# A change to a kernel

A Trainium2 kernel in Tile for eight cores. Each change is traced through the code before it is run; then its result is given, and at the end why.

## The inputs

From the reference program:

~~~python
D_MODEL = 1024
BATCH = 1
SEQ = 1024
DEPTH = 1
A_WIDTH = D_MODEL // 2
A_HEAD = 64
A_HEADS = A_WIDTH // A_HEAD
A_DECAY_RANK = 64
A_ICLR_RANK = 64
A_GATE_RANK = 128
GN_EPS = 64e-5
B_WIDTH = D_MODEL // 2
B_BLOCKS = 8
B_BLOCK = B_WIDTH // B_BLOCKS
CONV_WIDTH = 4
LRU_C = 8.0
IN_COLS = 3 * A_WIDTH + 2 * B_WIDTH + 2 * D_MODEL
N_GROUPS = 4
EXPERTS_PER_GROUP = 8
N_EXPERTS = N_GROUPS * EXPERTS_PER_GROUP
TOP_K = 2
D_EXPERT = 256
EPS = 1e-6
kernel_name = 'hybrid_rwkv7_rglru_hmoe_adaln'
~~~

The reference program's inputs, by name, type and shape, before any split over the cores:

~~~text
x: bfloat16 [1, 1024, 1024]
c: bfloat16 [1, 1024]
w_ada: bfloat16 [1, 1024, 6144]
b_ada: bfloat16 [1, 6144]
g_mix: bfloat16 [1, 1024]
w_in: bfloat16 [1, 1024, 4608]
mu_rkv: bfloat16 [1, 1536]
mu_wag: bfloat16 [1, 3, 1024]
w0: bfloat16 [1, 512]
w1: bfloat16 [1, 1024, 64]
w2: bfloat16 [1, 64, 512]
a0: bfloat16 [1, 512]
a1: bfloat16 [1, 1024, 64]
a2: bfloat16 [1, 64, 512]
g1: bfloat16 [1, 1024, 128]
g2: bfloat16 [1, 128, 512]
k_k: bfloat16 [1, 512]
k_a: bfloat16 [1, 512]
r_k: bfloat16 [1, 8, 64]
lnx_g: bfloat16 [1, 512]
lnx_b: bfloat16 [1, 512]
conv_w: bfloat16 [1, 4, 1, 512]
conv_b: bfloat16 [1, 512]
w_rgate: bfloat16 [1, 8, 64, 64]
b_rgate: bfloat16 [1, 512]
w_igate: bfloat16 [1, 8, 64, 64]
b_igate: bfloat16 [1, 512]
lam: bfloat16 [1, 512]
p_a: bfloat16 [1, 512, 1024]
p_b: bfloat16 [1, 512, 1024]
w_out: bfloat16 [1, 1024, 1024]
g_ffn: bfloat16 [1, 1024]
w_rg: bfloat16 [1, 1024, 4]
b_rg: bfloat16 [1, 4]
w_re: bfloat16 [1, 1024, 32]
b_re: bfloat16 [1, 32]
w1e: bfloat16 [1, 32, 1024, 256]
w3e: bfloat16 [1, 32, 1024, 256]
w2e: bfloat16 [1, 32, 256, 1024]
g_final: bfloat16 [1024]
w_ada_f: bfloat16 [1024, 2048]
b_ada_f: bfloat16 [2048]
~~~

## The kernel

This version passes the check below. Parts that the changes do not touch are left out, as marked.

~~~python
import math
from concourse import mybir
import concourse.bass as bass
from concourse.libnrt import PhysicalAddress
from concourse.replica_groups import get_dma_mask_from_physical, logical_to_physical_core_id
from concourse.kernels.custom_comms.mesh import tile_mesh_alltoall_device, tile_mesh_allgather_device
A = mybir.AluOpType
F = mybir.ActivationFunctionType
BF = mybir.dt.bfloat16
F32 = mybir.dt.float32
I32 = mybir.dt.int32
U32 = mybir.dt.uint32
ALLC = ("core_a", "core_b", "hbm")
G8 = [list(range(8))]
CW = 0.5 * math.exp(-0.5)
OFFS = {'Aak': 0,
 'Arb': 159776,
 'Ark': 161824,
 'Bt': 170016,
 'FT': 184352,
 'Gs': 143360,
 'H8': 88576,
 'Kt': 172064,
 'Lh': 32768,
 'M': 141312,
 'N': 141312,
 'No32': 145408,
 'No64': 147456,
 'Nt': 143360,
 'Pa': 192544,
 'Pb': 163872,
 'Pi': 63584,
 'Pm': 149504,
 'Psi': 145408,
 'Q0': 192544,
 'Q1': 196640,
 'Q2': 163872,
 'Qt0': 194592,
 'Qt1': 198688,
 'Qt2': 143360,
 'R': 28736,
 'Ro': 30816,
 'Sc': 61536,
 'St': 81920,
 'T1': 163872,
 'T1t': 165920,
 'T2': 200736,
 'T3': 165920,
 'T4': 186400,
 'T5': 194592,
 'T5t': 196640,
 'T6t': 165920,
 'Tt2': 141312,
 'Tt3': 184352,
 'Tt4': 188448,
 'Vt': 167968,
 'W': 86528,
 'X': 137216,
 'Y': 151584,
 'Y0': 157728,
 'ar': 133120,
 'av': 186400,
 'b16': 135168,
 'b1hl': 129184,
 'b2row': 36864,
 'b32': 135424,
 'bb': 18464,
 'bias': 211104,
 'blk': 207008,
 'bon': 133120,
 'bq': 188448,
 'brf': 210336,
 'brt': 18464,
 'bt0': 54112,
 'bt1': 54624,
 'bt_': 20512,
 'btmp': 28992,
 'bu0': 54368,
 'bu1': 54880,
 'c4': 44032,
 'ca': 37216,
 'cen': 208032,
 'chl': 174112,
 'csum': 38912,
 'cur': 45088,
 'cv': 210752,
 'cwa': 43008,
 'cws': 50240,
 'cwt': 44288,
 'cwv': 44160,
 'cx': 31808,
 'dg': 76896,
 'dl': 16416,
 'eg': 36864,
 'eid': 38912,
 'eidi': 50304,
 'eps': 211072,
 'ev': 16384,
 'fo0': 38912,
 'fo1': 39936,
 'fs': 102400,
 'fsq': 30720,
 'g1row': 133120,
 'g2row': 32768,
 'g2s': 135808,
 'gat': 153632,
 'gb': 151584,
 'gbn': 141312,
 'gbs': 33184,
 'gc': 36960,
 'ge': 36864,
 'gf': 33152,
 'gg': 135168,
 'gl': 155680,
 'gq': 32896,
 'h2b': 40960,
 'h2t': 32768,
 'hb': 202784,
 'heT0': 49152,
 'heT1': 49664,
 'hhl': 129024,
 'hin': 211200,
 'ho': 24608,
 'id2': 209376,
 'idb': 208864,
 'idf': 206496,
 'idx': 50176,
 'io11': 210944,
 'io128': 207520,
 'io20': 210848,
 'j128': 210496,
 'jofs': 211168,
 'k2': 155680,
 'kf': 16416,
 'kkn': 57440,
 'kt_': 16416,
 'la': 30784,
 'lane': 35968,
 'lg': 16416,
 'lm': 44032,
 'lnb': 143360,
 'lnk': 55392,
 'lp': 57440,
 'lt': 40960,
 'lv': 86016,
 'lw': 53344,
 'lwF': 53344,
 'm01': 133120,
 'm018': 210624,
 'm1g': 55136,
 'm1s': 53600,
 'm1t': 53632,
 'm2g': 210144,
 'm2s': 65536,
 'm2t': 4096,
 'm4': 44288,
 'mNb': 137984,
 'mT32': 138496,
 'mT64': 138752,
 'mTR': 137216,
 'mTb': 138240,
 'mg': 81920,
 'mhalf': 129088,
 'mhl': 90112,
 'minc': 137728,
 'mix': 122880,
 'mk': 126976,
 'mlow': 53600,
 'mod1': 129024,
 'mod2': 143872,
 'mt': 143360,
 'mup': 53856,
 'nid': 81024,
 'oh': 32768,
 'onesb': 209632,
 'onesf': 205984,
 'pab': 32768,
 'rbias': 126976,
 'rcv': 0,
 'rkk': 163872,
 'rs0': 129216,
 'rstd': 129248,
 'rt': 44416,
 'rv': 34816,
 's1': 129152,
 's2row': 38912,
 'sc_': 32768,
 'sdat': 35712,
 'sfrow': 36864,
 'sge': 32896,
 'sh01': 126976,
 'sh10': 83968,
 'shrow': 34816,
 'slot': 33024,
 'sq2': 98304,
 'sqd': 122880,
 'sqk': 53344,
 'sqs': 118784,
 'ss': 129120,
 'ssum': 35712,
 'sv': 2048,
 't8': 44480,
 'ta': 59488,
 'tg': 114688,
 'th0': 47104,
 'th1': 48128,
 'th_c': 37184,
 'thr': 211136,
 'ti': 184352,
 'tile_f': 36000,
 'tl': 31872,
 'tmq0': 61536,
 'tmq1': 16416,
 'tmq2': 2048,
 'toh': 35520,
 'tr': 0,
 'ustr': 209888,
 'v1a': 53344,
 'v1b': 209120,
 'v1t': 208544,
 'v1u': 88064,
 'v2': 81792,
 'v2d': 28736,
 'vals': 35904,
 'vc': 36896,
 'vct': 37152,
 'vid': 211008,
 'w13': 0,
 'w2a': 65536,
 'w2s': 135680,
 'wa1': 32800,
 'wa2': 32800,
 'wgc0': 81920,
 'wgc1': 90112,
 'wgc2': 98304,
 'wgc3': 106496,
 'whi': 66656,
 'win': 61536,
 'wl': 114688,
 'wlo': 71776,
 'wout': 49152,
 'wrf': 204832,
 'wrg': 81536,
 'wrs': 141312,
 'wrt': 22560,
 'x1T': 32768,
 'x1t': 94208,
 'xT': 0,
 'x_sb': 16416,
 'xc': 59488,
 'xc2': 24608,
 'xch': 26656,
 'xg0': 174112,
 'xg1': 176160,
 'xg2': 178208,
 'xg3': 180256,
 'xg4': 182304,
 'xgT0': 38912,
 'xgT1': 40960,
 'xm0': 20512,
 'xm1': 76896,
 'xm2': 114688,
 'xo': 28736,
 'xown': 190496,
 'ya': 88064,
 'yb': 159776,
 'yc': 81920,
 'yrv': 122880,
 'ysd': 137216,
 'ysq': 161824,
 'yt0': 43008,
 'yt1': 45056,
 'zer': 157728}
def input_shard_spec():
    c1 = (None, ALLC)
    return {
        "w0": c1, "a0": c1, "k_k": c1, "k_a": c1, "r_k": (None, ALLC, None), "lnx_g": c1, "lnx_b": c1,
        "conv_w": (None, None, None, ALLC), "conv_b": c1, "b_rgate": c1, "b_igate": c1, "lam": c1,
        "w2": (None, None, ALLC), "a2": (None, None, ALLC), "g2": (None, None, ALLC),
        "w_rgate": (None, ALLC, None, None), "w_igate": (None, ALLC, None, None),
    }
def kernel(tc, ins, outs):
    nc = tc.nc
    V, S, PE, PL, SY = nc.vector, nc.scalar, nc.tensor, nc.gpsimd, nc.sync
    pid = nc.partition_id()
    ins = {k: v[:] for k, v in ins.items()}
    outs = [o[:] for o in outs]
    with tc.sbuf_pool(name="sb", bufs=1) as sb, tc.psum_pool(name="ps", bufs=8) as pp:
        def T(name, shape, dt=F32):
            return sb.tile(shape, dt, name=name, tag=name, offset=OFFS[name])
        ps_n = [0]
        def PS(dt=F32):
            ps_n[0] += 1
            return pp.tile([128, 512 if dt == F32 else 1024], dt, name="ps%d" % ps_n[0], tag="ps")
        H = [slice(0, 64), slice(64, 128)]
        mm = PE.matmul
        with tc.manual_schedule():
            row = lambda ap: ap.flatten().rearrange("(r c) -> r c", c=128)
            off = {}
            def vec_tile(name, src, eng):
                o = 0
                t = T(name, [sum(k for _, k in src), 128], BF)
                for n, k in src:
                    off[n] = (name, o)
                    eng.dma_start(out=t[o:o + k, :], in_=row(ins[n]))
                    o += k
                return t
            vc = vec_tile("vc", [("c", 8)], SY)
            wa1 = T("wa1", [128, 8, 256], BF)
            wada = ins["w_ada"][0].rearrange("(k p) c -> p k c", p=128)
            S.dma_start(out=wa1[:], in_=wada[:, :, bass.ds(pid * 256, 256)])
            x_sb = T("x_sb", [128, 8, 1024], BF)
            def xload(i):
                SY.dma_start(out=x_sb[:, 2 * i:2 * i + 2, :], in_=ins["x"][0, i * 256:(i + 1) * 256, :].rearrange("(a p) d -> p a d", p=128))
            xload(0)
            v1a = vec_tile("v1a", [("g_mix", 8), ("b_ada", 48), ("mu_wag", 24)], SY)
            xload(1)
            m1s = T("m1s", [128, 2])
# ... lines 319 to 321 left out
            def late_loads():
                gate = nc.dram_tensor("gate_m1", [128, 2], F32)
                SY.dma_start(out=gate[:], in_=m1s[:])
                for q in (0, 1):
                    SY.dma_start(out=win[:, :, q, :], in_=wv[:, :, bass.ds(pid * 64 + 512 * q, 64)])
                xload(2)
                xload(3)
                for n, lo, hi in (("w1", 0, 64), ("a1", 64, 128), ("g1", 128, 256)):
                    SY.dma_start(out=wl[:, :, lo:hi], in_=ins[n][0].rearrange("(k p) c -> p k c", p=128))
                for q in (3, 2, 4):
                    SY.dma_start(out=win[:, :, q, :], in_=wv[:, :, bass.ds(pid * 64 + 512 * q, 64)])
            onesf = T("onesf", [128, 128])
            PL.memset(onesf[:], 1.0)
            idf = T("idf", [128, 128])
            PL.affine_select(idf[:], onesf[:], [[-1, 128]], A.is_equal, 0.0, base=0, channel_multiplier=1)
            mhalf = T("mhalf", [128, 8])
            V.memset(mhalf[:], -0.5)
            eps = T("eps", [128, 4])
            V.memset(eps[:, 0:1], 1e-12)
# ... lines 341 to 350 left out
            V.tensor_copy(idb[:], idf[:])
            mk = T("mk", [128, 1024], BF)
            PL.memset(mk[:], 1.0)
            PL.memset(mk[:, 0:1], 0.0)
            pv = PS(BF)
            PE.transpose(pv[:, 0:8], vc[:], idb[0:8, 0:8])
            vct = T("vct", [128, 8])
            V.tensor_copy(vct[:], pv[:, 0:8])
            VCA = lambda n, lo, hi: (v1t if off[n][0] == "v1a" else v1u)[:, off[n][1] + lo:off[n][1] + hi]
            VC = lambda n, j=0: VCA(n, 8 * j, 8 * j + 8)
            th_c = T("th_c", [128, 8])
            S.activation(th_c[:], vct[:], F.Tanh, scale=0.5)
            ca = T("ca", [128, 8])
            V.scalar_tensor_tensor(ca[:], th_c[:], 1.0, vct[:], A.add, A.mult)
            V.tensor_scalar(ca[:], ca[:], 0.5, None, A.mult)
            chl = T("chl", [128, 8, 2], BF)
            V.tensor_copy(chl[:, :, 0], ca[:])
            V.tensor_tensor(chl[:, :, 1], ca[:], chl[:, :, 0], A.subtract)
            def xtrans(i):
                pt = PS(BF)
                for k in range(8):
                    PE.transpose(pt[:, k * 128:(k + 1) * 128], x_sb[:, i, k * 128:(k + 1) * 128], idb[:])
                V.tensor_copy(xT[:, :, 1 + i * 128:1 + (i + 1) * 128], pt[:].rearrange("p (k c) -> p k c", k=8))
            ss = T("ss", [128, 8])
            sqs = T("sqs", [128, 1024])
            sqd = T("sqd", [128, 1024])
            def xsq(i, eng):
                if eng is S:
                    S.activation(sqs[:], x_sb[:, i, :], F.Square, accum_out=ss[:, i:i + 1])
                else:
                    V.scalar_tensor_tensor(sqd[:], x_sb[:, i, :], 1.0, x_sb[:, i, :], A.mult, A.mult, accum_out=ss[:, i:i + 1])
            xsq(0, S)
            xsq(1, S)
# ... lines 384 to 393 left out
            m1g = T("m1g", [128, 8, 2])
            tile_mesh_allgather_device(tc, m1g[:], m1s[:], "R P F -> S P R F", replica_groups=G8)
            late_loads()
            v2 = T("v2", [18, 64], BF)
# ... lines 398 to 410 left out
            for h in H:
                SY.dma_start(out=wrg[h, 0, :], in_=ins["w_rgate"][0, 0])
                SY.dma_start(out=wrg[h, 1, :], in_=ins["w_igate"][0, 0])
            w2s = T("w2s", [128, 64], BF)
            SY.dma_start(out=w2s[0:64, :], in_=ins["w2"][0])
            SY.dma_start(out=w2s[64:128, :], in_=ins["a2"][0])
            g2s = T("g2s", [128, 64], BF)
            SY.dma_start(out=g2s[:], in_=ins["g2"][0])
            v1b = vec_tile("v1b", [("g_ffn", 8), ("g_final", 8), ("b_ada_f", 16)], SY)
            wgc = [T("wgc%d" % b, [128, 8, 512], BF) for b in range(4)]
# ... lines 421 to 429 left out
            mup = T("mup", [128, 64])
            minc = T("minc", [128, 64])
            for h in range(2):
                PL.affine_select(mlow[H[h], :], onesf[H[h], 0:64], [[-1, 64]], A.is_gt, 0.0, base=0, channel_multiplier=1)
                PL.affine_select(mup[H[h], :], onesf[H[h], 0:64], [[1, 64]], A.is_gt, 0.0, base=0, channel_multiplier=-1)
                PL.affine_select(minc[H[h], :], onesf[H[h], 0:64], [[1, 64]], A.is_ge, 0.0, base=0, channel_multiplier=-1)
            b16 = T("b16", [128, 4, 16])
            b32 = T("b32", [128, 2, 32])
            for h in range(2):
                t1 = T("bt%d" % h, [128, 4, 16])
                PL.affine_select(t1[H[h], :, :], onesf[H[h], 0:64].rearrange("p (a b) -> p a b", a=4), [[-16, 4], [0, 16]], A.is_ge, 0.0, base=0, channel_multiplier=1)
                PL.affine_select(b16[H[h], :, :], t1[H[h], :, :], [[16, 4], [0, 16]], A.is_ge, 0.0, base=15, channel_multiplier=-1)
                t2 = T("bu%d" % h, [128, 2, 32])
                PL.affine_select(t2[H[h], :, :], onesf[H[h], 0:64].rearrange("p (a b) -> p a b", a=2), [[-32, 2], [0, 32]], A.is_ge, 0.0, base=0, channel_multiplier=1)
                PL.affine_select(b32[H[h], :, :], t2[H[h], :, :], [[32, 2], [0, 32]], A.is_ge, 0.0, base=31, channel_multiplier=-1)
            b16f = b16[:].rearrange("p a b -> p (a b)")
            b32f = b32[:].rearrange("p a b -> p (a b)")
            mNb = T("mNb", [128, 64])
            mTb = T("mTb", [128, 64])
            mT32 = T("mT32", [128, 64])
            mT64 = T("mT64", [128, 64])
            mTR = T("mTR", [128, 2, 64])
            m01 = T("m01", [128, 8, 64])
            PL.memset(m01[:], 1.0)
            PL.memset(m01[:, :, 0:1], 0.0)
            pv1 = PS(BF)
            PE.transpose(pv1[:, 0:80], v1a[:], idb[0:80, 0:80])
# ... lines 457 to 462 left out
            V.tensor_copy(id2[64:128, :], idf[64:128, 64:128])
            V.scalar_tensor_tensor(mNb[:], mlow[:], -1.0, b16f, A.mult, A.mult)
            V.scalar_tensor_tensor(mTb[:], mup[:], -1.0, b16f, A.mult, A.mult)
            V.scalar_tensor_tensor(mT32[:], mup[:], -1.0, b32f, A.mult, A.mult)
            V.scalar_tensor_tensor(mT64[:], mup[:], -1.0, mT32[:], A.mult, A.subtract)
            V.tensor_tensor(mT32[:], mT32[:], mTb[:], A.subtract)
            V.tensor_scalar(mTR[:, 0, :], mup[:], -1.0, None, A.mult)
            V.tensor_copy(mTR[:, 1, :], minc[:])
            mod1 = T("mod1", [128, 16])
            V.tensor_tensor(mod1[:], m1g[:].rearrange("p r f -> p (r f)"), VCA("b_ada", 0, 16), A.add)
            b1 = mod1[:, 0:8]
            s1 = T("s1", [128, 8])
            V.scalar_tensor_tensor(s1[:], mod1[:, 8:16], 1.0, VC("g_mix"), A.add, A.mult)
            b1hl = T("b1hl", [128, 8, 2], BF)
            V.tensor_copy(b1hl[:, :, 0], b1)
            V.tensor_tensor(b1hl[:, :, 1], b1, b1hl[:, :, 0], A.subtract)
            whi = T("whi", [128, 8, 320], BF)
            wlo = T("wlo", [128, 8, 320], BF)
            def wscale(k, lo, hi):
                wk = win[:, k, lo:hi, :].rearrange("p q c -> p (q c)")
                S.activation(whi[:, k, lo * 64:hi * 64], wk, F.Copy, scale=s1[:, k:k + 1])
                V.scalar_tensor_tensor(wlo[:, k, lo * 64:hi * 64], wk, s1[:, k:k + 1], whi[:, k, lo * 64:hi * 64], A.mult, A.subtract)
            for k in range(4):
                wscale(k, 0, 2)
# ... lines 487 to 490 left out
            def project(q):
                pq = PS()
                n = 0
                for k in range(8):
                    for w in (whi, wlo):
                        for h in range(2):
                            mm(pq[H[h], :], w[:, k, q * 64:(q + 1) * 64], xT[:, k, 1 + h * 512:1 + (h + 1) * 512], start=n == 0, stop=n == 15)
                        n += 1
                return pq
            def evict(q, pq):
                V.tensor_tensor(cur[:, q, 4:516], pq[:], R[:], A.mult)
                S.activation(cur[:, q, 4:516], cur[:, q, 4:516], F.Identity, bias=bias[:, q:q + 1])
                V.tensor_copy(cur[64:128, q, 0:4], cur[0:64, q, 512:516])
# ... lines 504 to 507 left out
            xsq(7, V)
            lwF = T("lwF", [128, 8, 256])
            PL.tensor_copy(lwF[:, :, 0:128], wl[:, :, 0:128])
            PL.tensor_copy(lwF[:, :, 128:256], wl[:, :, 128:256])
            rs0 = T("rs0", [128, 8])
            V.tensor_scalar(rs0[:], ss[:], 1.0 / 1024, 1e-6, A.mult, A.add)
            rstd = T("rstd", [128, 8])
            PL.tensor_tensor(rstd[:], rs0[:], mhalf[:], A.pow)
            for k in range(8):
                wscale(k, 2, 5)
            for i in range(8):
                if i % 2:
                    S.activation(dg[:, 1 + i * 128:1 + (i + 1) * 128], idf[:], F.Copy, scale=rstd[:, i:i + 1])
                else:
                    V.tensor_scalar(dg[:, 1 + i * 128:1 + (i + 1) * 128], idf[:], rstd[:, i:i + 1], None, A.mult)
            pR = PS()
            for i in range(8):
                mm(pR[H[i // 4], (i % 4) * 128:(i % 4 + 1) * 128], onesf[:, 0:64], dg[:, 1 + i * 128:1 + (i + 1) * 128], start=True, stop=True)
            pRo = PS()
            mm(pRo[:, 0:129], onesf[:], dg[:, bass.ds(pid * 128, 129)], start=True, stop=True)
            pq0 = project(0)
            xo = T("xo", [128, 8, 129], BF)
            V.tensor_copy(xo[:], xT[:, :, bass.ds(pid * 128, 129)])
            Ro = T("Ro", [128, 129])
            V.tensor_copy(Ro[:], pRo[:, 0:129])
            ho = T("ho", [128, 8, 129])
            V.tensor_tensor(ho[:], xo[:], Ro[:].unsqueeze(1).to_broadcast([128, 8, 129]), A.mult)
            for k in range(8):
                if k % 2:
                    S.activation(ho[:, k, :], ho[:, k, :], F.Identity, scale=s1[:, k:k + 1], bias=mod1[:, k:k + 1])
                else:
                    V.tensor_scalar(ho[:, k, :], ho[:, k, :], s1[:, k:k + 1], mod1[:, k:k + 1], A.mult, A.add)
            V.tensor_tensor(ho[:, :, 0], ho[:, :, 0], mk[:, bass.ds(pid * 128, 1)].to_broadcast([128, 8]), A.mult)
            dl = T("dl", [128, 8, 128])
            V.tensor_tensor(dl[:], ho[:, :, 0:128], ho[:, :, 1:129], A.subtract)
            xm = [T("xm%d" % j, [128, 8, 128]) for j in range(3)]
            for k in range(8):
                for j in range(2):
                    V.scalar_tensor_tensor(xm[j][:, k, :], dl[:, k, :], VC("mu_wag", j)[:, k:k + 1], ho[:, k, 1:129], A.mult, A.add)
            PL.tensor_tensor(xm[2][:], dl[:], VC("mu_wag", 2).unsqueeze(2).to_broadcast([128, 8, 128]), A.mult)
            PL.tensor_tensor(xm[2][:], xm[2][:], ho[:, :, 1:129], A.add)
            pb = PS()
            for q in range(5):
                for h in range(2):
                    for k in range(8):
                        mm(pb[H[h], 2 * q:2 * q + 2], win[:, k, q, :], b1hl[:, k, :], start=k == 0, stop=k == 7)
            bt = T("btmp", [128, 10])
            V.tensor_copy(bt[:], pb[:, 0:10])
            bias = T("bias", [128, 5])
            bv = bt[:].rearrange("p (a b) -> p a b", b=2)
            V.tensor_tensor(bias[:], bv[:, :, 0], bv[:, :, 1], A.add)
            v2d = T("v2d", [18, 128], BF)
            V.tensor_copy(v2d[:, 0:64], v2[:])
            V.tensor_copy(v2d[:, 64:128], v2[:])
            pv2 = PS(BF)
            PE.transpose(pv2[:, 0:18], v2d[:], idb[0:18, 0:18])
            cv = T("cv", [128, 18])
            V.tensor_copy(cv[:], pv2[:, 0:18])
            CV = lambda n, j=0: cv[:, c2[n] + j:c2[n] + j + 1]
            cx = T("cx", [128, 16])
            V.tensor_scalar(cx[:, 0:3], cv[:, c2["mu"]:c2["mu"] + 3], -1.0, 1.0, A.mult, A.add)
            V.tensor_scalar(cx[:, 3:5], cv[:, c2["w0"]:c2["w0"] + 2], 0.5, None, A.mult)
            V.tensor_scalar(cx[:, 5:6], CV("k_a"), 0.5, None, A.mult)
            V.tensor_scalar(cx[:, 6:7], CV("k_a"), -0.5, 1.0, A.mult, A.add)
            V.tensor_scalar(cx[:, 7:9], cv[:, c2["b_rgate"]:c2["b_rgate"] + 2], 0.5, None, A.mult)
            tl = T("tl", [128, 4])
            V.tensor_scalar(tl[:, 3:4], CV("lam"), -1.0, 0.0, A.mult, A.max)
            R = T("R", [128, 512])
            V.tensor_copy(R[:], pR[:])
            pL = PS()
            for k in range(8):
                for j in range(2):
                    mm(pL[H[j], 0:128], lwF[:, k, H[j]], xm[j][:, k, :], start=k == 0, stop=k == 7)
            for k in range(8):
                mm(pL[:, 128:256], lwF[:, k, 128:256], xm[2][:, k, :], start=k == 0, stop=k == 7)
            pq3 = project(3)
            mix = T("mix", [128, 3, 512])
            rr_, kk_, vv_ = mix[:, 0, :], mix[:, 1, :], mix[:, 2, :]
            def mixq(q):
                tmq = T("tmq%d" % q, [128, 512])
                S.activation(tmq[:], cur[:, q, 4:516], F.Copy, scale=cx[:, q:q + 1])
                V.scalar_tensor_tensor(mix[:, q, :], cur[:, q, 3:515], CV("mu", q), tmq[:], A.mult, A.add)
            evict(1, pq1)
            evict(0, pq0)
            mixq(1)
            mixq(0)
            la = T("la", [128, 2, 128])
            S.activation(la[0:64, 0, :], pL[0:64, 0:128], F.Tanh)
            V.tensor_copy(la[64:128, 0, :], pL[64:128, 0:128])
            S.activation(la[:, 1, :], pL[:, 128:256], F.Tanh, scale=0.5)
            V.tensor_scalar(la[:, 1, :], la[:, 1, :], 0.5, 0.5, A.mult, A.add)
            lp = T("lp", [128, 2, 2, 128], BF)
            V.tensor_copy(lp[:, 0], la[:])
            V.tensor_tensor(lp[:, 1], la[:], lp[:, 0], A.subtract)
            lg = T("lg", [128, 8, 512], BF)
            tile_mesh_allgather_device(tc, lg[:], lp[:].rearrange("p a b c -> p (a b c)"), "R P F -> S P R F", replica_groups=G8)
            lgv = lg[:].rearrange("p r (a b c) -> p r a b c", a=2, b=2)
            sqk = T("sqk", [128, 512])
            S.activation(sqk[:], kk_, F.Square, scale=CV("k_k"))
            S.activation(tl[:, 0:1], CV("lam"), F.Abs)
            S.preload_act_table_set("natural_log_exp_and_others")
            S.activation(tl[:, 1:2], tl[:, 0:1], F.Exp, scale=-1.0)
            S.activation(tl[:, 2:3], tl[:, 1:2], F.Ln, bias=1.0)
            V.tensor_tensor(cx[:, 9:10], tl[:, 2:3], tl[:, 3:4], A.add)
            V.tensor_scalar(cx[:, 9:10], cx[:, 9:10], 4.0, None, A.mult)
            hhl = T("hhl", [128, 2, 8, 128], BF)
            V.tensor_copy(hhl[:, 0], ho[:, :, 1:129])
            V.tensor_tensor(hhl[:, 1], ho[:, :, 1:129], hhl[:, 0], A.subtract)
            pkk = PS()
            mm(pkk[:], blk[:], sqk[:], start=True, stop=True)
            lnk = T("lnk", [128, 512])
            S.activation(lnk[:], pkk[:], F.Ln, bias=eps[:, 0:1])
            S.activation(lnk[:], lnk[:], F.Exp, scale=-0.5)
            S.preload_act_table_set("exp_and_others")
            kkn = T("kkn", [128, 512])
            V.scalar_tensor_tensor(kkn[:], kk_, CV("k_k"), lnk[:], A.mult, A.mult)
            pq2 = project(2)
            evict(3, pq3)
            xc = T("xc", [128, 512])
            xc2 = T("xc2", [128, 512])
            V.tensor_scalar(xc[:], cur[:, 3, 4:516], CV("conv", 3), CV("conv_b"), A.mult, A.add)
            V.scalar_tensor_tensor(xc2[:], cur[:, 3, 3:515], CV("conv", 2), xc[:], A.mult, A.add)
            V.scalar_tensor_tensor(xc[:], cur[:, 3, 2:514], CV("conv", 1), xc2[:], A.mult, A.add)
            V.scalar_tensor_tensor(xc2[:], cur[:, 3, 1:513], CV("conv", 0), xc[:], A.mult, A.add)
            xch = T("xch", [128, 2, 512], BF)
            S.copy(xch[:, 0, :], xc2[:])
            V.tensor_tensor(xch[:, 1, :], xc2[:], xch[:, 0, :], A.subtract)
            tg = T("tg", [128, 16, 128])
            def gate_units():
                for b in range(4):
                    pgt = PS()
                    for j in range(4):
                        n = 0
                        for k in range(8):
                            for l in range(2):
                                mm(pgt[:, j * 128:(j + 1) * 128], wgc[b][:, k, j * 128:(j + 1) * 128], hhl[:, l, k, :], start=n == 0, stop=n == 15)
                                n += 1
                                if n % 4 == 0:
                                    gdone[b] = (pgt, b * 16 + j * 4 + n // 4)
                                    yield
            gdone = {}
            gu = gate_units()
            def fill(n):
                for _ in range(n):
                    next(gu, None)
            def gate_tanh(b):
                S.activation(tg[:, b * 4:b * 4 + 4, :].rearrange("p a t -> p (a t)"), gdone[b][0][:], F.Tanh, scale=0.5)
            pz, pa, pgg = PS(), PS(), PS()
            for h in range(2):
                for l in range(2):
                    rr = slice(h * 4, h * 4 + 4)
                    mm(pz[H[h], :], w2s[0:64, :], lgv[0:64, rr, l, 0, :], start=l == 0, stop=l == 1)
            for h in range(2):
                for l in range(2):
                    rr = slice(h * 4, h * 4 + 4)
                    mm(pa[H[h], :], w2s[64:128, :], lgv[64:128, rr, l, 0, :], start=l == 0, stop=l == 1)
                    mm(pgg[H[h], :], g2s[:], lgv[:, rr, l, 1, :], start=l == 0, stop=l == 1)
            pq4 = project(4)
            lw = T("lw", [128, 8, 64])
            fl = lambda t: t[:].rearrange("p c t -> p (c t)")
            S.activation(fl(lw), pz[:], F.Tanh, scale=0.5, bias=cx[:, 3:4])
            ta = T("ta", [128, 512])
            S.activation(ta[:], pa[:], F.Tanh, scale=0.5, bias=cx[:, 4:5])
            V.tensor_scalar(lw[:], lw[:], 1.0, None, A.add)
            Sc = T("Sc", [128, 8, 64])
            V.tensor_tensor_scan(fl(Sc), m01[:].rearrange("p c t -> p (c t)"), fl(lw), 0.0, A.mult, A.add)
            Pm = T("Pm", [128, 8, 65])
            V.memset(Pm[:, :, 0:1], 1.0)
            Pi = T("Pi", [128, 8, 64])
            S.activation(Pi[:], Sc[:], F.Exp, scale=CW)
            S.activation(Pm[:, :, 1:65], Sc[:], F.Exp, scale=-CW)
            gat = T("gat", [128, 512])
            S.copy(gat[:], pgg[:])
            c8 = lambda ap: ap.rearrange("p (c t) -> p c t", c=8)
            kf = T("kf", [128, 512])
            PL.tensor_scalar(kf[:], ta[:], cx[:, 5:6], cx[:, 6:7], A.mult, A.add)
            k2 = T("k2", [128, 512])
            PL.tensor_tensor(k2[:], kk_, kf[:], A.mult)
            bb = T("bb", [128, 512])
            V.scalar_tensor_tensor(bb[:], ta[:], 1.0, kkn[:], A.add, A.mult)
            bt_ = T("bt_", [128, 8, 64])
            V.scalar_tensor_tensor(bt_[:], c8(bb[:]), 0.5, Pi[:], A.mult, A.mult)
            ar = T("ar", [128, 8, 2, 64])
            V.tensor_tensor(ar[:, :, 0, :], c8(kkn[:]), Pm[:, :, 0:64], A.mult)
            V.tensor_tensor(ar[:, :, 1, :], c8(rr_), Pm[:, :, 1:65], A.mult)
            kt_ = T("kt_", [128, 8, 64])
            V.tensor_tensor(kt_[:], c8(k2[:]), Pi[:], A.mult)
            wrt = T("wrt", [128, 8, 36], BF)
            SY.dma_start(out=wrt[:, :, 0:4], in_=ins["w_rg"][0].rearrange("(k p) c -> p k c", p=128))
            SY.dma_start(out=wrt[:, :, 4:36], in_=ins["w_re"][0].rearrange("(k p) c -> p k c", p=128))
            brt = T("brt", [1, 36], BF)
            SY.dma_start(out=brt[:, 0:4], in_=ins["b_rg"])
            SY.dma_start(out=brt[:, 4:36], in_=ins["b_re"])
            hall = nc.dram_tensor("hall", [1024, 1024], BF)
            ybuf = nc.dram_tensor("ybuf", [1024, 1024], BF)
            zer = T("zer", [128, 1024], BF)
            def prod(width, lhs, rhs):
                nb = (8 * width) // 512
                ts = [PS() for _ in range(nb)]
                per = 512 // width
                for c in range(8):
                    for h in range(2):
                        mm(ts[c // per][H[h], (c % per) * width:(c % per + 1) * width], lhs(c, h), rhs(c, h), start=True, stop=True)
                return ts
            bt_l = lambda c, h: bt_[H[h], c, :]
            kt_l = lambda c, h: kt_[H[h], c, :]
            ar_l = lambda c, h: ar[H[h], c, :, :].rearrange("p a t -> p (a t)")
            a_l = lambda c, h: ar[H[h], c, 0, :]
            idh = lambda c, h: idf[H[h], H[h]]
            nidh = lambda c, h: nid[H[h], H[h]]
            m8 = lambda m: m[:].unsqueeze(1).to_broadcast([128, 8, 64])
            p8 = lambda p: p[:].rearrange("p (c t) -> p c t", c=8)
            sq = lambda t: (lambda c, h: t[H[h], c, :])
            pN = prod(64, a_l, bt_l)[0]
            N = T("N", [128, 8, 64])
            V.tensor_tensor(N[:], p8(pN), m8(mNb), A.mult)
            pTR = prod(128, bt_l, ar_l)
            Nt = T("Nt", [128, 8, 64])
# ... lines 726 to 729 left out
            Ark = T("Ark", [128, 8, 64])
            m4 = lambda m: m[:].unsqueeze(1).to_broadcast([128, 4, 64])
            for b in range(2):
                p4 = pTR[b][:].rearrange("p (c a t) -> p c a t", c=4, a=2)
                V.tensor_tensor(Nt[:, b * 4:b * 4 + 4, :], p4[:, :, 0, :], m4(mTb), A.mult)
                V.tensor_tensor(No32[:, b * 4:b * 4 + 4, :], p4[:, :, 0, :], m4(mT32), A.mult)
                V.tensor_tensor(No64[:, b * 4:b * 4 + 4, :], p4[:, :, 0, :], m4(mT64), A.mult)
                V.tensor_tensor(Arb[:, b * 4:b * 4 + 4, :], p4[:, :, 1, :], m4(minc), A.mult)
            T1 = T("T1", [128, 8, 64])
            T1t = T("T1t", [128, 8, 64])
            V.tensor_tensor(T1[:], N[:], m8(id2), A.add)
            V.tensor_tensor(T1t[:], Nt[:], m8(id2), A.add)
            pKR = prod(128, kt_l, ar_l)
            mneg = mTR[:, 0, :]
            for b in range(2):
                p4 = pKR[b][:].rearrange("p (c a t) -> p c a t", c=4, a=2)
                V.tensor_tensor(Aak[:, b * 4:b * 4 + 4, :], p4[:, :, 0, :], mneg.unsqueeze(1).to_broadcast([128, 4, 64]), A.mult)
                V.tensor_tensor(Ark[:, b * 4:b * 4 + 4, :], p4[:, :, 1, :], m4(minc), A.mult)
            Vt = T("Vt", [128, 8, 64])
            Bt = T("Bt", [128, 8, 64])
            Kt = T("Kt", [128, 8, 64])
            X = T("X", [128, 8, 128])
            v8 = vv_.rearrange("p (c t) -> p c t", c=8)
            S.copy(Bt[:], p8(prod(64, bt_l, idh)[0]))
            S.copy(Kt[:], p8(prod(64, kt_l, idh)[0]))
            S.copy(X[:, :, 0:64], p8(prod(64, a_l, nidh)[0]))
            evict(2, pq2)
            mixq(2)
            V.tensor_tensor(gb[:], pq4[:], R[:], A.mult)
            fill(4)
            S.copy(Vt[:], p8(prod(64, lambda c, h: v8[H[h], c, :], idh)[0]))
            pg = [PS(), PS()]
            for j in range(2):
                for h in range(2):
                    for l in range(2):
                        mm(pg[j][H[h], :], wrg[H[h], j, :], xch[H[h], l, :], start=l == 0, stop=l == 1)
            pm2 = PS()
            for i in range(6):
# ... lines 768 to 774 left out
            PL.memset(zer[:], 0.0)
            SY.dma_start(out=ybuf[:].rearrange("(r p) d -> p r d", p=128), in_=zer[:].unsqueeze(1).to_broadcast([128, 8, 1024]))
            onesb = T("onesb", [128, 128], BF)
            PL.memset(onesb[:], 1.0)
            ustr = T("ustr", [128, 128], BF)
            PL.affine_select(ustr[:], onesb[:], [[1, 128]], A.is_gt, 0.0, base=0, channel_multiplier=-1)
            PL.tensor_tensor(ustr[:], ustr[:], onesb[:], A.subtract)
            thr = T("thr", [128, 7])
            PL.iota(thr[:], [[128, 7]], base=128, channel_multiplier=0, allow_small_or_imprecise_dtypes=True)
# ... lines 784 to 799 left out
            NX = 5
# ... lines 801 to 806 left out
            ti = T("ti", [128, 512])
            S.activation(tr[:], pg[0][:], F.Tanh, scale=0.5, bias=cx[:, 7:8])
            S.activation(ti[:], pg[1][:], F.Tanh, scale=0.5, bias=cx[:, 8:9])
            sv = T("sv", [128, 512])
            V.tensor_scalar(sv[:], tr[:], cx[:, 9:10], cx[:, 9:10], A.mult, A.add)
            V.scalar_tensor_tensor(ti[:], ti[:], 1.0, xc2[:], A.add, A.mult)
            tsv = tr
            S.activation(tsv[:], sv[:], F.Tanh)
            av = T("av", [128, 512])
            S.activation(av[:], sv[:], F.Exp, scale=-1.0)
            bq = T("bq", [128, 512])
            V.tensor_tensor(bq[:], av[:], av[:], A.mult)
# ... lines 819 to 824 left out
            m2g = T("m2g", [128, 8, 6])
            tile_mesh_allgather_device(tc, m2g[:], m2s[:], "R P F -> S P R F", replica_groups=G8)
            fill(4)
            pab = T("pab", [128, 8, 1024], BF)
# ... lines 829 to 834 left out
            for j in range(4):
                SY.dma_start(out=w13[:, j, :, 0:256], in_=ins["w1e"][0][bass.ds(pid + 8 * j, 1)].rearrange("o (k p) f -> p (o k) f", p=128))
                SY.dma_start(out=w13[:, j, :, 256:512], in_=ins["w3e"][0][bass.ds(pid + 8 * j, 1)].rearrange("o (k p) f -> p (o k) f", p=128))
                SY.dma_start(out=w2a[:, j], in_=ins["w2e"][0][bass.ds(pid + 8 * j, 1)].rearrange("o (k p) f -> p (o k) f", p=128))
            xown = T("xown", [128, 1024], BF)
            SY.dma_start(out=xown[:], in_=ins["x"][0, bass.ds(pid * 128, 128), :])
            def tt(name):
                return T(name, [128, 8, 64])
            Q, Qt, Tc, Tt = N, Nt, T1, T1t
            for j in range(4):
# ... lines 845 to 853 left out
                if j == 1:
                    lnb = T("lnb", [128, 512])
                    S.preload_act_table_set("natural_log_exp_and_others")
                    S.activation(lnb[:], bq[:], F.Ln, bias=eps[:, 1:2])
                    S.activation(lnb[:], lnb[:], F.Exp, scale=0.5)
                    V.scalar_tensor_tensor(ti[:], ti[:], 0.5, lnb[:], A.mult, A.mult)
                    hb = T("hb", [128, 512])
# ... lines 861 to 876 left out
            def bcast(name, j0, dt):
                t = T(name, [128, 1024], dt)
                for b in range(2):
                    px = PS()
                    for j in range(4):
                        sel = idb[0:48, j0 + b * 4 + j:j0 + b * 4 + j + 1].to_broadcast([48, 128])
                        mm(px[:, j * 128:(j + 1) * 128], sel, mt[:, 0, :], start=True, stop=dt == BF)
                        if dt == F32:
                            mm(px[:, j * 128:(j + 1) * 128], sel, mt[:, 1, :], start=False, stop=True)
                    S.copy(t[:, b * 512:(b + 1) * 512], px[:])
                return t
            M = T("M", [128, 8, 128])
# ... lines 889 to 895 left out
            FT = tt("FT")
            V.tensor_tensor(FT[:], p8(prod(64, m1_l, sq(Bt))[0]), m8(id2), A.add)
            def prod2(l1, r1, l2, r2):
                p = PS()
                for c in range(8):
                    for h in range(2):
                        o = p[H[h], c * 64:(c + 1) * 64]
                        mm(o, l1(c, h), r1(c, h), start=True, stop=False)
                        mm(o, l2(c, h), r2(c, h), start=False, stop=True)
                return p
# ... lines 906 to 910 left out
            W = tt("W")
# ... lines 912 to 915 left out
            def ysplit(src, dp, h, lo_eng):
                d = ysd[H[dp], h * 4:h * 4 + 4, :, :]
                s4 = src[H[h], :].rearrange("p (r t) -> p r t", r=4)
                S.copy(d[:, :, 0, :], s4)
                if h == dp:
                    V.tensor_tensor(d[:, :, 1, :], s4, d[:, :, 0, :], A.subtract)
                else:
                    f = T("sh%d%d" % (dp, h), [128, 512])
                    S.copy(f[H[dp], :], src[H[h], :])
                    V.tensor_tensor(d[:, :, 1, :], f[H[dp], :].rearrange("p (r t) -> p r t", r=4), d[:, :, 0, :], A.subtract)
# ... lines 926 to 965 left out
            Y = T("Y", [128, 512])
# ... lines 967 to 1164 left out
            def egather(i):
                PL.indirect_dma_start(xgs[i % NX][:], None, hall[:], bass.IndirectOffsetOnAxis(ap=idx[:, i:i + 1], axis=0), bounds_check=1023, oob_is_err=False)
            ew = {}
            scat = []
            def estage_t(i):
                sfx = "%d" % (i % 2)
                xg = xgs[i % NX]
                pt = PS(BF)
                for k in range(8):
                    PE.transpose(pt[:, k * 128:(k + 1) * 128], xg[:, k * 128:(k + 1) * 128], idb[:])
                xgT = T("xgT" + sfx, [128, 1024], BF)
                V.tensor_copy(xgT[:, 0:512], pt[:, 0:512])
                S.copy(xgT[:, 512:1024], pt[:, 512:1024])
                e = slice(i, i + 1) if i < 4 else bass.ds(PE.value_load(eidi[0:1, i - 4:i - 3], min_val=0, max_val=3), 1)
                ew[i] = (xgT, e)
# ... lines 1180 to 1218 left out
            def overflow(lo, hi):
                for i in range(lo, hi):
                    egather(i)
                estage_t(lo)
                for i in range(lo, hi):
                    if i + 1 < hi:
                        estage_t(i + 1)
                    estage_h(i)
                    estage_y(i)
# ... lines 1228 to 1254 left out
            def route(arm):
                r = arm.logical % 8
                ph = lambda q: logical_to_physical_core_id(arm.logical - r + q, arm.node_id_4)
                return r, ph
# ... lines 1259 to 1276 left out
~~~

## The check

Each version is built for the chip and then run in the instruction-level simulator with its race detector on. The run must end, and the outputs must be finite and agree with the reference within bounds. A version can fail by a data race, a semaphore race, a deadlock, NaN or inf, wrong values, a read of memory that it has not written, or a refusal by the build. The simulator fills memory that was never written with NaN and refuses most reads of bytes that still belong to an earlier tile. Tile gives a tile its slot at its first write; tiles of one tag take their slots in the order in which the code first writes them, while other ready work may be reordered; a deadlock over slots is found when the kernel is built.

## Change 1, to the kernel above

~~~diff
--- before.py
+++ after.py
@@ -532,25 +532,38 @@
             V.tensor_copy(Ro[:], pRo[:, 0:129])
             ho = T("ho", [128, 8, 129])
             V.tensor_tensor(ho[:], xo[:], Ro[:].unsqueeze(1).to_broadcast([128, 8, 129]), A.mult)
-            for k in range(8):
-                if k % 2:
+            for k in (0, 1, 2, 3, 4, 5, 6, 7):
+                if k in (1, 3, 5):
                     S.activation(ho[:, k, :], ho[:, k, :], F.Identity, scale=s1[:, k:k + 1], bias=mod1[:, k:k + 1])
                 else:
                     V.tensor_scalar(ho[:, k, :], ho[:, k, :], s1[:, k:k + 1], mod1[:, k:k + 1], A.mult, A.add)
-            V.tensor_tensor(ho[:, :, 0], ho[:, :, 0], mk[:, bass.ds(pid * 128, 1)].to_broadcast([128, 8]), A.mult)
             dl = T("dl", [128, 8, 128])
-            V.tensor_tensor(dl[:], ho[:, :, 0:128], ho[:, :, 1:129], A.subtract)
             xm = [T("xm%d" % j, [128, 8, 128]) for j in range(3)]
-            for k in range(8):
-                for j in range(2):
-                    V.scalar_tensor_tensor(xm[j][:, k, :], dl[:, k, :], VC("mu_wag", j)[:, k:k + 1], ho[:, k, 1:129], A.mult, A.add)
-            PL.tensor_tensor(xm[2][:], dl[:], VC("mu_wag", 2).unsqueeze(2).to_broadcast([128, 8, 128]), A.mult)
-            PL.tensor_tensor(xm[2][:], xm[2][:], ho[:, :, 1:129], A.add)
+            K2 = [slice(0, 4), slice(4, 8)]
+            for kk in K2:
+                V.tensor_tensor(ho[:, kk, 0], ho[:, kk, 0], mk[:, bass.ds(pid * 128, 1)].to_broadcast([128, 4]), A.mult)
+                V.tensor_tensor(dl[:, kk, :], ho[:, kk, 0:128], ho[:, kk, 1:129], A.subtract)
+            for j, kr in ((0, range(0, 4)), (0, range(4, 8)), (2, range(4, 8))):
+                for k in kr:
+                    S.activation(xm[j][:, k, :], dl[:, k, :], F.Copy, scale=VC("mu_wag", j)[:, k:k + 1])
+            PL.tensor_tensor(xm[2][:, 0:4, :], dl[:, 0:4, :], VCA("mu_wag", 16, 20).unsqueeze(2).to_broadcast([128, 4, 128]), A.mult)
+            for kk in K2:
+                for k in range(kk.start, kk.stop):
+                    V.scalar_tensor_tensor(xm[1][:, k, :], dl[:, k, :], VC("mu_wag", 1)[:, k:k + 1], ho[:, k, 1:129], A.mult, A.add)
+                V.tensor_tensor(xm[0][:, kk, :], xm[0][:, kk, :], ho[:, kk, 1:129], A.add)
+                PL.tensor_tensor(xm[2][:, kk, :], xm[2][:, kk, :], ho[:, kk, 1:129], A.add)
             pb = PS()
             for q in range(5):
                 for h in range(2):
                     for k in range(8):
                         mm(pb[H[h], 2 * q:2 * q + 2], win[:, k, q, :], b1hl[:, k, :], start=k == 0, stop=k == 7)
+            pL = PS()
+            for kk in K2:
+                for j in (1, 0):
+                    for k in range(kk.start, kk.stop):
+                        mm(pL[H[j], 0:128], lwF[:, k, H[j]], xm[j][:, k, :], start=k == 0, stop=k == 7)
+            for k in range(8):
+                mm(pL[:, 128:256], lwF[:, k, 128:256], xm[2][:, k, :], start=k == 0, stop=k == 7)
             bt = T("btmp", [128, 10])
             V.tensor_copy(bt[:], pb[:, 0:10])
             bias = T("bias", [128, 5])
@@ -561,6 +574,21 @@
             V.tensor_copy(v2d[:, 64:128], v2[:])
             pv2 = PS(BF)
             PE.transpose(pv2[:, 0:18], v2d[:], idb[0:18, 0:18])
+            R = T("R", [128, 512])
+            V.tensor_copy(R[:], pR[:])
+            la = T("la", [128, 2, 128])
+            lp = T("lp", [128, 2, 2, 128], BF)
+            S.activation(la[0:64, 0, :], pL[0:64, 0:128], F.Tanh)
+            V.tensor_copy(la[64:128, 0, :], pL[64:128, 0:128])
+            V.tensor_copy(lp[:, 0, 0], la[:, 0])
+            V.tensor_tensor(lp[:, 1, 0], la[:, 0], lp[:, 0, 0], A.subtract)
+            S.activation(la[:, 1, :], pL[:, 128:256], F.Tanh, scale=0.5)
+            V.tensor_scalar(la[:, 1, :], la[:, 1, :], 0.5, 0.5, A.mult, A.add)
+            V.tensor_copy(lp[:, 0, 1], la[:, 1])
+            V.tensor_tensor(lp[:, 1, 1], la[:, 1], lp[:, 0, 1], A.subtract)
+            lg = T("lg", [128, 8, 512], BF)
+            tile_mesh_allgather_device(tc, lg[:], lp[:].rearrange("p a b c -> p (a b c)"), "R P F -> S P R F", replica_groups=G8)
+            lgv = lg[:].rearrange("p r (a b c) -> p r a b c", a=2, b=2)
             cv = T("cv", [128, 18])
             V.tensor_copy(cv[:], pv2[:, 0:18])
             CV = lambda n, j=0: cv[:, c2[n] + j:c2[n] + j + 1]
@@ -572,14 +600,6 @@
             V.tensor_scalar(cx[:, 7:9], cv[:, c2["b_rgate"]:c2["b_rgate"] + 2], 0.5, None, A.mult)
             tl = T("tl", [128, 4])
             V.tensor_scalar(tl[:, 3:4], CV("lam"), -1.0, 0.0, A.mult, A.max)
-            R = T("R", [128, 512])
-            V.tensor_copy(R[:], pR[:])
-            pL = PS()
-            for k in range(8):
-                for j in range(2):
-                    mm(pL[H[j], 0:128], lwF[:, k, H[j]], xm[j][:, k, :], start=k == 0, stop=k == 7)
-            for k in range(8):
-                mm(pL[:, 128:256], lwF[:, k, 128:256], xm[2][:, k, :], start=k == 0, stop=k == 7)
             pq3 = project(3)
             mix = T("mix", [128, 3, 512])
             rr_, kk_, vv_ = mix[:, 0, :], mix[:, 1, :], mix[:, 2, :]
@@ -591,17 +611,6 @@
             evict(0, pq0)
             mixq(1)
             mixq(0)
-            la = T("la", [128, 2, 128])
-            S.activation(la[0:64, 0, :], pL[0:64, 0:128], F.Tanh)
-            V.tensor_copy(la[64:128, 0, :], pL[64:128, 0:128])
-            S.activation(la[:, 1, :], pL[:, 128:256], F.Tanh, scale=0.5)
-            V.tensor_scalar(la[:, 1, :], la[:, 1, :], 0.5, 0.5, A.mult, A.add)
-            lp = T("lp", [128, 2, 2, 128], BF)
-            V.tensor_copy(lp[:, 0], la[:])
-            V.tensor_tensor(lp[:, 1], la[:], lp[:, 0], A.subtract)
-            lg = T("lg", [128, 8, 512], BF)
-            tile_mesh_allgather_device(tc, lg[:], lp[:].rearrange("p a b c -> p (a b c)"), "R P F -> S P R F", replica_groups=G8)
-            lgv = lg[:].rearrange("p r (a b c) -> p r a b c", a=2, b=2)
             sqk = T("sqk", [128, 512])
             S.activation(sqk[:], kk_, F.Square, scale=CV("k_k"))
             S.activation(tl[:, 0:1], CV("lam"), F.Abs)
@@ -610,9 +619,6 @@
             S.activation(tl[:, 2:3], tl[:, 1:2], F.Ln, bias=1.0)
             V.tensor_tensor(cx[:, 9:10], tl[:, 2:3], tl[:, 3:4], A.add)
             V.tensor_scalar(cx[:, 9:10], cx[:, 9:10], 4.0, None, A.mult)
-            hhl = T("hhl", [128, 2, 8, 128], BF)
-            V.tensor_copy(hhl[:, 0], ho[:, :, 1:129])
-            V.tensor_tensor(hhl[:, 1], ho[:, :, 1:129], hhl[:, 0], A.subtract)
             pkk = PS()
             mm(pkk[:], blk[:], sqk[:], start=True, stop=True)
             lnk = T("lnk", [128, 512])
@@ -631,7 +637,6 @@
             V.scalar_tensor_tensor(xc2[:], cur[:, 3, 1:513], CV("conv", 0), xc[:], A.mult, A.add)
             xch = T("xch", [128, 2, 512], BF)
             S.copy(xch[:, 0, :], xc2[:])
-            V.tensor_tensor(xch[:, 1, :], xc2[:], xch[:, 0, :], A.subtract)
             tg = T("tg", [128, 16, 128])
             def gate_units():
                 for b in range(4):
@@ -692,6 +697,7 @@
             V.tensor_tensor(ar[:, :, 1, :], c8(rr_), Pm[:, :, 1:65], A.mult)
             kt_ = T("kt_", [128, 8, 64])
             V.tensor_tensor(kt_[:], c8(k2[:]), Pi[:], A.mult)
+            V.tensor_tensor(xch[:, 1, :], xc2[:], xch[:, 0, :], A.subtract)
             wrt = T("wrt", [128, 8, 36], BF)
             SY.dma_start(out=wrt[:, :, 0:4], in_=ins["w_rg"][0].rearrange("(k p) c -> p k c", p=128))
             SY.dma_start(out=wrt[:, :, 4:36], in_=ins["w_re"][0].rearrange("(k p) c -> p k c", p=128))
@@ -749,6 +755,9 @@
             Bt = T("Bt", [128, 8, 64])
             Kt = T("Kt", [128, 8, 64])
             X = T("X", [128, 8, 128])
+            hhl = T("hhl", [128, 2, 8, 128], BF)
+            V.tensor_copy(hhl[:, 0], ho[:, :, 1:129])
+            V.tensor_tensor(hhl[:, 1], ho[:, :, 1:129], hhl[:, 0], A.subtract)
             v8 = vv_.rearrange("p (c t) -> p c t", c=8)
             S.copy(Bt[:], p8(prod(64, bt_l, idh)[0]))
             S.copy(Kt[:], p8(prod(64, kt_l, idh)[0]))
~~~

### Trace

1. Inventory, in the diff's order.
- `ho` affine: k=7 moves from ACT to VectorE; the indices are the same.
- `ho[:, :, 0]` mask and `dl` are split into k halves 0:4 and 4:8.
- `xm[0]` becomes an ACT scale plus a VectorE add; `xm[1]` stays on VectorE; `xm[2]` takes its product from GpSimd for k 0..3 and from ACT for k 4..7, then GpSimd adds.
- `pL` matmuls move up to just after `pb`, with order kk, j, k; the same PSUM tag "ps".
- `R`, `la`, `lp`, `lg`, the all-gather and `lgv` move ahead of `cv`, hence ahead of `project(3)`, `evict` and `mixq`.
- `hhl` moves from before `pkk` to after `X = T(...)`.
- `xch[:, 1, :]` moves to after `kt_`.
- `OFFS` is untouched.

2. The split arithmetic. Is every element of `xm` produced? j=0: ACT writes k 0..3 then 4..7, and VectorE adds `ho` over both halves. j=1: one fused op for each k, 0..7. j=2: GpSimd writes `[:, 0:4, :]` from `VCA("mu_wag", 16, 20)`, which are columns 16..19, the first four of `VC("mu_wag", 2)`. ACT writes k 4..7 with columns 20..23. GpSimd then adds both halves. `dl[:, kk, :]` precedes all of them, and the mask of column 0 precedes `dl` in each half. Operands are SBUF on GpSimd, and ACT's `[128,1]` scale is a form the Trainium skill gives for ACTIVATE. The values are covered.

3. `pL` accumulation. Does the new order break a group? Per half: j=1, k 0..3 with start at k=0; j=0, k 0..3 with start at k=0; then j=1, k 4..7 and j=0, k 4..7 with stop at 7. `H[0]` covers quadrants 0 and 1, `H[1]` quadrants 2 and 3. The Trainium skill (PSUM page) says a starting matmul clears bits per bank and quadrant written, and that groups in different quadrants are independent. Columns 128:256 start only after both groups have stopped, so clearing the bank's bits then loses nothing. The sums hold.

4. PSUM slots. `pR`, `pRo`, `pq0`, `pq1`, `pb`, `pL`, `pv2`, `pq3` are at most eight tiles. `pRo` is freed by the copy to `Ro`, `pb` by `bt`, and `pL` now by `la`, earlier than before. `pv2` now comes after `pL`; it is read by `cv`, which does not depend on later tiles. No shortage shows here.

5. Offsets of the moved `R`, `la`, `lp`. `R` is 28736..30784. It shares bytes with `v2d` (28736..28992), `btmp` (28992..29032) and `xo` (28736..30800). `xo` is read by `ho`, `btmp` by `bias`, `v2d` by the `pv2` transpose, all written above `R` in the new code. `la` is 30784..31808, over `Ro` (30816..31332), last read by `ho`. `lp` is 57440..58464, inside `lwF` (53344..61536), whose last readers are the `pL` matmuls, issued before it; `lp` also depends on `la`, hence on `pL`. These close by those readers' positions.

6. Offset of the moved `lg`. It is [128, 8, 512] in bf16: 8 x 512 x 2 = 8192 bytes, 16416..24608. Below it lie `dl` (16416..20512) and `xm0` (20512..24608). Their last readers are the `xm` ops and the `pL` matmuls, all earlier. So the first write of `lg` can get its space.

7. Who takes 16416 next? `mixq(1)` writes `T("tmq%d" % q, [128, 512])`, and `tmq1` is at 16416: 512 x 4 = 2048 bytes, 16416..18464. In the old order `mixq(1)` ran before the gather, so `tmq1` was dead when `lg` came. Now `lg` is written first, and `mixq(1)` still stands below, before the reads of `lg`. Does anything read `lg` before `mixq(1)`? `lgv` is read only by the `pz`, `pa` and `pgg` matmuls, after `project(2)`, the `xc` chain and `xch`. So `tmq1` asks for bytes of a tile whose readers all come later.

8. Does that close a circle? Tile releases a tile after all its accessors. `S.activation(tmq[:], cur[:, q, 4:516], ...)` for q=1 is the first write of `tmq1`, and it must wait for the release of `lg`, that is for the `pz`/`pa`/`pgg` matmuls on TensorE. TensorE runs its matmuls in program order, and `mm(pkk[:], blk[:], sqk[:], ...)` stands before them. `sqk` comes from `S.activation(sqk[:], kk_, F.Square, ...)`, which is behind the `tmq1` write on ACT's strict FIFO, and `kk_` is itself `mix[:, 1, :]`, made from `tmq1`. So: `tmq1` waits for `pz`, `pz` stands behind `pkk`, `pkk` waits for `sqk`, `sqk` waits for `tmq1`. No schedule opens this, because `manual_schedule` keeps the written order and the data dependence alone joins `sqk` to `tmq1`.

9. `hhl` moved late. It is 129024..133120 and its sources are `ho[:, :, 1:129]`. `ho` is 8 x 129 x 4 = 4128 bytes, 24608..28736. `xc2` is at 24608..26656 and `xch` at 26656..28704, both inside `ho`. The old code read `ho` into `hhl` before `xc2` was written. The new code writes `V.scalar_tensor_tensor(xc2[:], ...)` first and reads `ho` far below, after `X = T(...)`. The write of `xc2` then waits for the release of `ho`, whose last readers are two later VectorE ops on the same in-order queue. This is a second circle, on VectorE alone.

10. Remaining moves. `xch[:, 1, :]` is now written after `kt_`, from `xc2` and `xch[:, 0, :]`; its reader is the `pg` loop, which follows, so that is ordered. `hhl` is read by `gate_units` first at the printed `fill(4)`, after its new place; the small unprinted span at 726 to 729 cannot change steps 8 and 9.

11. Weighing. The arithmetic and PSUM changes are sound. Two lifetime inversions over fixed offsets are certain: `lg` against `tmq1`, met first, and `ho` against `xc2`/`xch`. Since the space of a tile is held until its last accessor, both appear as waits that can never be met, rather than as overwritten data; a read of another tile's bytes would be the alternative if the overlap were let through. The forecast is a deadlock over slots, found at the build.

Verdict before the run: it deadlocks (chance of passing: 3 in 100).

### Result

The version deadlocked.

~~~text
concourse.bass_interp.DeadlockException: Deadlock detected!
Tile wrt_885 (needed by I-886, InstDMACopy from kernel.py::702) is waiting for a slot of tag 'wrt' (without tag= or offset=, a tile's tag is its name) of pool 'sb' (bufs=1); live tiles on the bytes of that tag's free slots: lg_685.
Tile tmq1_742 (needed by I-743, InstActivation from kernel.py::608) is waiting for a slot of tag 'tmq1' (without tag= or offset=, a tile's tag is its name) of pool 'sb' (bufs=1); live tiles on the bytes of that tag's free slots: lg_685.
If tiles on the same bytes must be live at the same time, give one of them other bytes, for example with offset= or a larger ring window.
Core 0, ins I-744, InstTensorScalarPtr from kernel.py::609 deadlocked waiting for instruction I-743, InstActivation from kernel.py::608 to complete in instruction I-744
Core 0, ins I-746, InstActivation from kernel.py::608 deadlocked waiting for instruction I-743, InstActivation from kernel.py::608 to start in instruction I-746
Core 0, ins I-747, InstTensorScalarPtr from kernel.py::609 deadlocked waiting for instruction I-746, InstActivation from kernel.py::608 to complete in instruction I-747
Core 0, ins I-747, InstTensorScalarPtr from kernel.py::609 deadlocked waiting for instruction I-744, InstTensorScalarPtr from kernel.py::609 to start in instruction I-747
Core 0, ins I-749, InstActivation from kernel.py::615 deadlocked waiting for instruction I-744, InstTensorScalarPtr from kernel.py::609 to complete in instruction I-749
Core 0, ins I-749, InstActivation from kernel.py::615 deadlocked waiting for instruction I-746, InstActivation from kernel.py::608 to start in instruction I-749
Core 0, ins I-750, InstActivation from kernel.py::616 deadlocked waiting for instruction I-749, InstActivation from kernel.py::615 to start in instruction I-750
Core 0, ins I-751, InstLoadActFuncSet from kernel.py::617 deadlocked waiting for instruction I-750, InstActivation from kernel.py::616 to start in instruction I-751
[cut]
~~~

## Trying a fix

Step 8 found the reported circle: `tmq1_742` waits on live `lg_685`; `wrt_885` waits there as a consequence. Step 9 found the second. `tmq1` needs bytes outside `lg`, keeping the early gather; `hhl` must read `ho` before `xc2` takes its bytes.

~~~diff
--- before.py
+++ after.py
@@ -211,5 +211,5 @@
  'tl': 31872,
  'tmq0': 61536,
- 'tmq1': 16416,
+ 'tmq1': 63584,
  'tmq2': 2048,
  'toh': 35520,
@@ -633,4 +633,7 @@
             xc2 = T("xc2", [128, 512])
             V.tensor_scalar(xc[:], cur[:, 3, 4:516], CV("conv", 3), CV("conv_b"), A.mult, A.add)
+            hhl = T("hhl", [128, 2, 8, 128], BF)
+            V.tensor_copy(hhl[:, 0], ho[:, :, 1:129])
+            V.tensor_tensor(hhl[:, 1], ho[:, :, 1:129], hhl[:, 0], A.subtract)
             V.scalar_tensor_tensor(xc2[:], cur[:, 3, 3:515], CV("conv", 2), xc[:], A.mult, A.add)
             V.scalar_tensor_tensor(xc[:], cur[:, 3, 2:514], CV("conv", 1), xc2[:], A.mult, A.add)
@@ -756,7 +759,4 @@
             Kt = T("Kt", [128, 8, 64])
             X = T("X", [128, 8, 128])
-            hhl = T("hhl", [128, 2, 8, 128], BF)
-            V.tensor_copy(hhl[:, 0], ho[:, :, 1:129])
-            V.tensor_tensor(hhl[:, 1], ho[:, :, 1:129], hhl[:, 0], A.subtract)
             v8 = vv_.rearrange("p (c t) -> p c t", c=8)
             S.copy(Bt[:], p8(prod(64, bt_l, idh)[0]))
~~~

`tmq1` now covers 63584..65632, inside `win`, whose last readers are the `pb` matmuls; `tmq0` ends at 63584 and `Pi` comes after `mixq(1)`. `hhl` precedes the first `xc2` write and follows every reader of the small tiles below it. `wrt` then waits only for earlier-issued `lg` readers. The remaining risk is a left-out tile or an ordering fault behind the deadlock, which seems small. Chance of passing: 85 in 100.

The patched version passed the check.

The patched version passed. The patch cures the slot deadlock and keeps the early gather; it was not run on a chip. It gives up part of the change: `hhl` is written before `xc2`, later than in the kernel above but before `X`. Other bytes for `xc2` and `xch` are the other place to mend. The run tested both edits together, so neither alone is proven, nor is the second circle shown by a message.

## Why change 1 failed

The deciding rule comes from the message: tiles on the same bytes cannot be live together. So a tile may take bytes only if every read of the tile before it can finish without the newcomer. The kernel before the change kept to that twice: `mixq(1)` preceded the gather, and `hhl` read `ho` before `xc2` was written.

On a chip. The build stops while the instructions are being ordered, so no program exists and nothing reaches a chip.

The trace in hindsight. Steps 7 and 8 decided the reported fault, and the message confirms the wait of `tmq1` for `lg` and the chain to I-749. The TensorE end, `pkk` before `pz`, lies outside the printed message and closes the circle by the code.

Step 8 rested on a guess about `manual_schedule`; the order of the tag "ps" gives `pkk` before `pz` without it. Step 10 guessed that left-out lines 726 to 729 do not matter; `No32`, `No64`, `Arb` and `Aak` are used just below and allocated nowhere in print, and their four `T` calls would fill those four lines, which supports the guess.

Step 9's second circle, `xc2` and `xch` inside `ho`, is not named in the printed part and was not run alone. No data joins `hhl` to `xc2`, so this circle rests on VectorE keeping the written order, and step 11's word "certain" goes further than the message. The lines in which an instruction waits for an earlier one of its own engine to start, as I-747 does for I-744, support that order.

To carry over. When a change moves a write up or a last read down among tiles with fixed offsets, list every tile first written between the new first write and the last read, and check its byte range against the longer-lived tile; then see whether that last read depends, through data, tag order or the order of an engine's queue, on the tile that is kept waiting.
